# A change to a kernel

A Trainium2 kernel in Tile. Each change is traced through the code before it is run; then its result is given, and at the end why.

## The inputs

From the reference program:

~~~python
D_MODEL = 1024
BATCH = 1
SEQ = 1024
DEPTH = 2
CTX_LEN = 256
GRID_W = 64
N_MIXERS = 3
MIXER_POOL = 0
MIXER_ATTN = 1
MIXER_RET = 2
POOL_WINDOWS = (2, 4, 8, 16)
POOL_GROUP = D_MODEL // 4
ATTN_HEADS = 8
ATTN_KV_HEADS = 2
ATTN_HEAD_DIM = D_MODEL // ATTN_HEADS
ATTN_GROUP = ATTN_HEADS // ATTN_KV_HEADS
Q_BLOCK = 128
ROPE_THETA = 10000.0
RET_HEADS = 4
RET_DK = D_MODEL // RET_HEADS
RET_DV = 2 * D_MODEL // RET_HEADS
RET_CHUNK = 128
D_FF = 2816
CONV_WIDTH = 3
EPS = 1e-6
kernel_name = 'hybrid_pool_gqa_retention_convffn_dit'
_drawn_inputs = setup_inputs
def setup_inputs(seed: int = 0) -> dict:
    key = jax.random.key(seed)
    ks = jax.random.split(key, 22)
    n_pool, n_attn, n_ret = _layer_counts()
    d = D_MODEL
    def nrm(k, shape):
        return jax.random.normal(k, shape, jnp.float32)
    def w(k, shape, fan_in, gain=1.0):
        return nrm(k, shape) * (gain * fan_in ** -0.5)
    def ones_noise(k, shape):
        return 1.0 + 0.05 * nrm(k, shape)
    decay_base = jnp.asarray(np.log(2.0 ** (5 + np.arange(RET_HEADS)) - 1.0).astype(np.float32))
    return {
        'x': nrm(ks[0], (BATCH, SEQ, d)),
        'c': nrm(ks[1], (BATCH, d)),
        'ctx': nrm(ks[2], (BATCH, CTX_LEN, d)),
        'c_ctx': nrm(ks[3], (d,)),
        'ada_w': w(ks[4], (DEPTH, d, 6 * d), d, 0.5),
        'ada_b': 0.01 * nrm(ks[5], (DEPTH, 6 * d)),
        'norm_w': ones_noise(ks[6], (DEPTH, 2, d)),
        'pool_w': w(ks[7], (n_pool, 4, POOL_GROUP, POOL_GROUP), POOL_GROUP),
        'pool_b': 0.01 * nrm(ks[8], (n_pool, d)),
        'pool_scale': ones_noise(ks[9], (n_pool, d)),
        'attn_w_qkv': w(ks[10], (n_attn, d, (ATTN_HEADS + 2 * ATTN_KV_HEADS) * ATTN_HEAD_DIM), d),
        'attn_q_gain': ones_noise(ks[11], (n_attn, ATTN_HEAD_DIM)),
        'attn_k_gain': ones_noise(ks[12], (n_attn, ATTN_HEAD_DIM)),
        'attn_w_o': w(ks[13], (n_attn, ATTN_HEADS * ATTN_HEAD_DIM, d), ATTN_HEADS * ATTN_HEAD_DIM),
        'ret_w_in': w(ks[14], (n_ret, d, 2 * RET_HEADS * RET_DK + 2 * RET_HEADS * RET_DV), d),
        'ret_decay_logit': decay_base[None, None, :] + 0.1 * nrm(ks[15], (n_ret, 2, RET_HEADS)),
        'ret_gn_w': ones_noise(ks[16], (n_ret, RET_HEADS * RET_DV)),
        'ret_w_out': w(ks[17], (n_ret, RET_HEADS * RET_DV, d), RET_HEADS * RET_DV),
        'ffn_w_up': w(ks[18], (DEPTH, d, 2 * D_FF), d),
        'ffn_conv_w': w(ks[19], (DEPTH, CONV_WIDTH, 2 * D_FF), CONV_WIDTH),
        'ffn_conv_b': 0.01 * nrm(ks[20], (DEPTH, 2 * D_FF)),
        'ffn_w_down': w(ks[21], (DEPTH, D_FF, d), D_FF),
    }
def setup_inputs(seed=0):
    import zlib
    import numpy as np
    out = dict(_drawn_inputs(seed))
    spreads = {}
    factors = {'ctx': 8.0,
     'c_ctx': 3.441,
     'ada_b': 3.839,
     'pool_b': 8.0,
     'pool_scale': 3.914,
     'attn_q_gain': 8.0,
     'attn_k_gain': 8.0,
     'ffn_conv_b': 8.0}
    for name, (base, spread) in spreads.items():
        noise = np.random.default_rng([zlib.crc32(name.encode()), seed]).standard_normal(out[name].shape)
        drawn = base * np.exp(spread * noise) if base else spread * noise
        out[name] = __import__('jax').numpy.asarray(drawn.astype(out[name].dtype))
    for name, factor in factors.items():
        out[name] = (out[name] * factor).astype(out[name].dtype)
    return out
~~~

## The kernel

This version passes the check below. Parts that the changes do not touch are left out, as marked.

~~~python
from contextlib import ExitStack
import numpy as np
import concourse.bass as bass
import concourse.tile as tile
from concourse import mybir
from concourse.masks import make_identity
from concourse._compat import with_exitstack
F32 = mybir.dt.float32
F32R = mybir.dt.float32r
AF = mybir.ActivationFunctionType
ALU = mybir.AluOpType
AX = mybir.AxisListType
# ... lines 13 to 16 left out
KT = D // P
LAT = 1024
# ... lines 19 to 22 left out
DFF = 2816
NJ = DFF // P
# ... lines 25 to 64 left out
def backbone(ctx: ExitStack, tc: tile.TileContext, io, out: bass.AP):
    nc = tc.nc
    x_in = io["x"].rearrange("b s d -> (b s) d")
    ctx_in = io["ctx"].rearrange("b s d -> (b s) d")
    ada_w = io["ada_w"]
    dram = ctx.enter_context(tc.tile_pool(name="dram", bufs=1, space=DRAM))
    x1_d = dram.tile([TOK, D], F32, name="x1_d")
    x2_d = dram.tile([LAT, D], F32, name="x2_d")
    g0_d = [dram.tile([P, TOK], F32, name=f"g0_d{j}") for j in range(NJ)]
    sg0_d = [dram.tile([2, P, LAT], F32, name=f"sg0_d{f}") for f in range(NJ // 2)]
    tw0_d = [dram.tile([2, P, D], F32, name=f"tw0_d{f}") for f in range(NJ // 2)]
# ... lines 76 to 78 left out
    cp = ctx.enter_context(tc.tile_pool(name="const", bufs=1))
    pp = ctx.enter_context(tc.tile_pool(name="psum", bufs=1, space=PSUM))
# ... lines 81 to 84 left out
    conv = [cp.tile([P, 4, 2 * NJ], F32, name=f"conv{l}") for l in range(2)]
# ... lines 86 to 95 left out
    def at(kb, *shape, r=False):
        n, o = int(np.prod(shape)), int(round(kb * 1024))
        key = o, n, r
        if key not in placed:
            placed[key] = nc.alloc_sbuf_tensor_at(
                f"a{o}_{n}{'r' if r else ''}", [P, n], F32R if r else F32, offset=arena0 + o).ap()
        v = placed[key]
        if len(shape) == 2:
            v = v.rearrange("p (a b) -> p a b", b=shape[1])
        elif len(shape) == 3:
            v = v.rearrange("p (a b c) -> p a b c", b=shape[1], c=shape[2])
        return v
# ... lines 108 to 113 left out
    def bank(b):
        return psum[:, b * 512 : (b + 1) * 512]
# ... lines 116 to 127 left out
    def split(hi, lo, src, lo_eng=None):
        nc.scalar.copy(hi, src)
        (lo_eng or nc.gpsimd).tensor_tensor(out=lo, in0=src, in1=hi.bitcast(F32), op=ALU.subtract)
    def mm3(ps, lh, ll, rh, rl, first, last, shared=False):
        nc.tensor.matmul(ps, lh, rh, start=first, stop=False, skip_group_check=shared)
        nc.tensor.matmul(ps, lh, rl, start=False, stop=False, skip_group_check=shared)
        nc.tensor.matmul(ps, ll, rh, start=False, stop=last, skip_group_check=shared)
# ... lines 135 to 176 left out
    def row_mm(ps, src, s, first, groups=range(4)):
# ... lines 178 to 247 left out
        wt, k, ps = loaded.pop(n), n % KT, bank(7)[:, 0:256]
# ... lines 249 to 300 left out
    def window(kt, o, n):
        g = kt // 2
# ... lines 303 to 312 left out
        ps = one()
        for q, (i, a, b, sh) in enumerate(parts):
            nc.tensor.matmul(ps[:, a - o : b - o], tm(i, kt * P, (kt + 1) * P), scaled[i][:, a + sh : b + sh],
                             start=q == 0, stop=q == len(parts) - 1, skip_group_check=True)
        hi, lo = (d[:, o : o + n] for d in dts[kt])
        split(hi, lo, ps[:, 0:n], nc.vector)
    def fold_scale(s, kt):
        g, b = divmod(kt, 2)
        hi, lo, a = pwl[s][0][:, g, b], pwl[s][1][:, g, b], mod[:, 0, 1, s, kt : kt + 1]
        nc.scalar.activation(hi, pwr[:, g, b], AF.Copy, scale=a)
        nc.vector.scalar_tensor_tensor(out=lo, in0=pwr[:, g, b], scalar=a, in1=hi.bitcast(F32),
# ... lines 324 to 330 left out
        row_parts(x, at(141, 256, r=True), at(142, 256), gate_t)
# ... lines 332 to 335 left out
    def mix(i):
        s = int(i >= NLT)
        ps = pairs()
        for g in range(4):
            for b in range(2):
                hi, lo = (d[:, i * P : (i + 1) * P] for d in dts[2 * g + b])
                mm3(ps[:, g * 256 : (g + 1) * 256], hi, lo, pwl[s][0][:, g, b], pwl[s][1][:, g, b], b == 0,
# ... lines 343 to 370 left out
        row_parts(x, at(129, 256, r=True), at(130, 256), bias_t)
    def bias_in(s):
        ps = psum[:, 4 * 512 : 6 * 512]
# ... lines 374 to 407 left out
    for kt in range(KT):
        on(12.8 + 1.4 * kt, lambda kt=kt: window(kt, 0, 512))
        on(28 + 1.8 * kt, lambda kt=kt: window(kt, 512, 512))
        on(41 + 0.7 * kt, lambda kt=kt: window(kt, LAT, CTX))
# ... lines 412 to 421 left out
        on(t + 1.3, lambda u=u, q=q: ada_turn(u, bank(6)))
    on(arrive(7) + 1.5, lambda: scale_cols(0, 0, 2))
    for s in range(2):
        for kt in range(KT):
            on((33.5, 50)[s] + 0.4 * kt, lambda s=s, kt=kt: fold_scale(s, kt))
    t = arrive(23) + 1.5
    on(t, shift_a)
    on(t + 4, lambda: shift_b(bank(6)))
    on(t + 6, *(lambda s=s: bias_in(s) for s in range(2)))
    on(t + 8, rows_load2)
    on(72, rows_in2)
    on(arrive(31) + 1.5, lambda: scale_cols(0, 1, 2))
    for n, i in enumerate((0, 1, 8, 9, 2, 3, 4, 5, 6, 7)):
        t = 48 + 3.5 * n
        on(t, lambda i=i: mix(i))
        t = max(t + 3, 53 + 2.4 * n)
        on(t, lambda i=i: mix_out(i, nc.gpsimd))
        if i not in EARLY:
            on(t + 0.1, lambda i=i: square2(i), lambda i=i: keep(i))
    for n, i in enumerate((8, 9, 0, 1)):
        on(70 + 0.3 * n, lambda i=i: add_bias(i, nc.vector), lambda i=i: keep(i), lambda i=i: square2(i))
    on(71.5, lambda: rstd_of(8, 10))
    on(71.6, lambda: norm2(8, True), lambda: norm2(9, True))
    on(73, lambda: rstd_of(0, 4))
    on(73.1, *(lambda i=i: norm2(i, True) for i in range(4)))
    h2 = {0: (at(0, KT, 512, r=True), at(16, KT, 512, r=True)),
          512: (at(32, KT, 512, r=True), at(48, KT, 512, r=True)),
          LAT: (at(64, KT, CTX, r=True), at(72, KT, CTX, r=True))}
    hfr = Ring(at(120 + q, CTX) for q in range(4))
    T3 = 0.648
    def hl(kb, *shape):
        n = int(np.prod(shape)) / 256
        return at(kb, *shape, r=True), at(kb + n, *shape, r=True)
    def play(pe, acts):
        acts = sorted(acts, key=lambda a: a[0])
        t = n = 0
        for dur, fn in pe:
            while n < len(acts) and acts[n][0] <= t + 1e-6:
                acts[n][1]()
                n += 1
            fn()
            t += dur
        for _, fn in acts[n:]:
            fn()
    def span(pe):
        return sum(d for d, _ in pe)
    NH2, HC = NJ // 2, 512
    def tt2(o, x, y, op):
        return lambda: nc.vector.tensor_tensor(out=o, in0=x, in1=y, op=op)
    def sums_load(src, dst):
        nc.sync.dma_start(dst.rearrange("p a b -> p (a b)"), src)
    def kept(dst, wa, wb):
        return [lambda q=q, w=w: nc.sync.dma_start(dst[q], w.rearrange("p a b -> p (a b)")) for q, w in enumerate((wa, wb))]
    def units_sums(dst, wa, wb, swap=False):
        (a11, a21), (a12, a22) = ((w[:, swap], w[:, 1 - swap]) for w in (wa, wb))
        return [tt2(a22, a21, a22, ALU.add), tt2(a21, a11, a21, ALU.subtract), tt2(a11, a22, a11, ALU.subtract),
                tt2(a12, a12, a11, ALU.subtract)], kept(dst, wa, wb)
    def weights_sums(dst, wa, wb):
        b11, b12, b21, b22 = wa[:, 0], wa[:, 1], wb[:, 0], wb[:, 1]
        return [tt2(b11, b12, b11, ALU.subtract), tt2(b12, b22, b12, ALU.subtract), tt2(b22, b22, b11, ALU.subtract),
                tt2(b21, b21, b22, ALU.subtract)], kept(dst, wa, wb)
    def side_sums(w_dn, g_d, tw_d, sg_d, swap):
        r = [([w_dn[f], w_dn[f + NH2]], lambda wa, wb, f=f: weights_sums(tw_d[f], wa, wb)) for f in range(NH2)]
        u = [([g_d[f][:, 0:LAT], g_d[f + NH2][:, 0:LAT]], lambda wa, wb, f=f: units_sums(sg_d[f], wa, wb, swap)) for f in range(NH2)]
        return r[:-1] + u + r[-1:]
    HK = KT // 2
    last = NJ - 1
    co = LAT
    w_up0 = io["ffn_w_up"][0].rearrange("(k p) f -> p k f", p=P)
    feat0 = {0: at(176, KT, 512), 512: at(192, KT, 512)}
    flo0 = {0: at(176, KT, 512, r=True), 512: at(192, KT, 512, r=True)}
    t_f32 = (feat0[0][:, :HK], feat0[512][:, HK:], feat0[512][:, :HK], feat0[0][:, HK:])
    t_sp = [(at(o, HK, 512, r=True), lo) for o, lo in
# ... lines 495 to 501 stand in the diff
    OPS = ("a11", "s2", "a12", "s1", "s3", "s4", "a21", "a22")
    place = {(j, op): slots[((0, 1, 8, 9), (2, 3, 4, 5))[j][n]] for j in range(2) for n, op in enumerate(PLAIN)}
    place.update({(j, op): slots[(8 * (j - 2) + n) % 10] for j in range(2, NJ) for n, op in enumerate(OPS)})
    sfa, sfb = at(128, HK, P), at(130, HK, P)
    s1c0, vsum0, rsum0 = [at(52, 512), at(132, 512)], at(48, 512), at(50, 512)
    cs0, csc = (at(32, LAT), at(36, LAT)), (at(134, CTX), at(135, CTX))
    cs_early = at(112, LAT), at(116, LAT)
    wr0 = {}
    def w0_load(j):
        for part in range(2):
            wr0[j, part] = at(raw_kb[2 * (j % 2) + part], KT, P)
            c = part * DFF + j * P
            nc.sync.dma_start(wr0[j, part], w_up0[:, :, c : c + P])
    def w0_make(j, op):
        g, v = wr0[j, 0], wr0[j, 1]
        a11, a12, a21, a22 = g[:, :HK], g[:, HK:], v[:, :HK], v[:, HK:]
        def tt(o, x, y, f):
            nc.gpsimd.tensor_tensor(out=o, in0=x, in1=y, op=f)
        src = {"a11": a11, "a12": a12, "a21": a21, "a22": a22, "s1": sfa, "s2": sfb, "s3": sfa, "s4": sfb}[op]
        if op == "s2":
            tt(sfa, a21, a22, ALU.add)
            tt(sfb, sfa, a11, ALU.subtract)
        elif op == "s3":
            tt(sfa, a11, a21, ALU.subtract)
        elif op == "s4":
            tt(sfb, a12, sfb, ALU.subtract)
        split(*place[j, op], src)
    STEP = {1: "a11", 2: "a12", 3: "s4", 4: "a22", 5: "s1", 6: "s2", 7: "s3", "Ga": "a11", "Gb": "a12", "Va": "a21", "Vb": "a22"}
    def banks0(j):
        g = 2 * (j % 2)
        return {1: g, 2: g, 6: 6, 5: 6, 3: g + 1, 7: 4, 4: 4}
    def ctx_ps(j, value):
        if j > 1:
            return bank(7)[:, CTX * value : CTX * value + CTX]
        return bank(((6, 2), (4, 5))[j][value])[:, 0:CTX]
    def step0(j, p):
        wh, wl = place[j, STEP[p]]
        if isinstance(p, int):
            (xhi, xlo), ps, first, n = x0[p], bank(banks0(j)[p]), p in (1, 6, 3, 7), 512
        else:
            q = int(p[1] == "b")
            (xhi, xlo), n, first = half_of(co, q), CTX, not q
            ps = ctx_ps(j, p[0] == "V")
        last_ = isinstance(p, int) or not first
        def mm(k):
            mm3(ps, wh[:, k], wl[:, k], xhi[:, k], xlo[:, k], first and not k, last_ and k == HK - 1, True)
        return [(T3 * n / 512, lambda k=k: mm(k)) for k in range(HK)]
    def plain0(j, half, o):
        ps = bank(((0, 4), (2, 6))[j][half] + o // 512)
        def mm(k):
            wh, wl = place[j, PLAIN[2 * half + k // HK]]
            mm3(ps, wh[:, k % HK], wl[:, k % HK], h2[o][0][:, k], h2[o][1][:, k], not k, k == KT - 1)
        return [(T3, lambda k=k: mm(k)) for k in range(KT)]
    def plus(out_, ps, other):
        nc.vector.tensor_tensor(out=out_, in0=ps, in1=other, op=ALU.add)
    def conv_ops(l, j, half, dst, src, n):
        cv, f = conv[l], half * NJ + j
        def ident():
            nc.scalar.activation(dst, src, AF.Identity, scale=cv[:, 1, f : f + 1], bias=cv[:, 3, f : f + 1])
        def tap(t):
            d = t - 1
            lo, hi = max(0, -d), min(n, n - d)
            nc.vector.scalar_tensor_tensor(out=dst[:, lo:hi], in0=src[:, lo + d : hi + d], scalar=cv[:, t, f : f + 1],
                                           in1=dst[:, lo:hi], op0=ALU.mult, op1=ALU.add)
        r = [ident, lambda: tap(0), lambda: tap(2)]
        return r if half else r + [lambda: nc.scalar.activation(dst, dst, AF.Silu)]
    def timed(t, gaps, fns):
        return [(t + g, fn) for g, fn in zip(gaps, fns)]
    def gated(j, c0, c1, a):
        n = c0.shape[1]
        nc.vector.tensor_tensor(out=c1, in0=c0, in1=c1, op=ALU.mult)
        nc.sync.dma_start(g0_d[j][:, a : a + n], c1)
    def ctx_acts(j, tg, tv):
        r = timed(tg, (0.1, 0.6, 1.0, 1.5), conv_ops(0, j, 0, csc[0], ctx_ps(j, 0), CTX))
        r += timed(tv, (0.1, 0.6, 1.0), conv_ops(0, j, 1, csc[1], ctx_ps(j, 1), CTX))
        return r + [(tv + 1.6, lambda: gated(j, *csc, LAT))]
    def lat_acts(j, t12, t21, tg, silu=3.8):
        g, v = 1024 * (j % 2), (6 if j == 1 else 4) * 512
        cs = cs0 if j else cs_early
        r = timed(t12, (0.8, 1.8, 2.8, silu), conv_ops(0, j, 0, cs[0], psum[:, g : g + LAT], LAT))
        r += timed(t21, (0.9, 1.9, 2.9), conv_ops(0, j, 1, cs[1], psum[:, v : v + LAT], LAT))
        return r + [(tg, lambda: gated(j, *cs, 0))]
    def up0_acts(j, end):
        b = banks0(j)
        b0, b1, bx, b2, b3 = (bank(n) for n in (b[1], b[3], 6, 4, 5))
        t12 = max(end[j, 3], end[j, 5] + 0.75) + 0.05
        t21 = max(end[j, 4] + 0.05, t12 + 2.85)
        tg = max(t21 + 4.1, end.get((j + 1, 6), 0) + 0.1)
        sums = [
            (end[j, 1] - 0.06, lambda: nc.scalar.copy(s1c0[j % 2], b0)),
            (end[j, 6], lambda: plus(vsum0, bx, s1c0[j % 2])),
            (end[j, 5], lambda: plus(rsum0, bx, s1c0[j % 2])),
            (end[j, 7], lambda: plus(b3, b2, rsum0)),
# ... lines 595 to 601 stand in the diff
                wr0[j, p] = at(raw_kb[2 * (j % 2) + p], KT, P)
                c = p * DFF + j * P
                nc.sync.dma_start(wr0[j, p], w_up0[:, :, c : c + P])
            queue((j, p), raw_kb[2 * (j % 2) + p], fn)
    queue_up(0)
    for n in range(5 * KT, 6 * KT):
        queue_ada(n, raw_kb[(n + 2) % 4])
    queue_up(1)
    queue_up(2)
    pump()
    def made(j, ops, free=()):
        for op in ops:
            w0_make(j, op)
        for p in free:
            pump((j, p))
    on(83, lambda: made(0, ("a11", "a12"), (0,)))
    on(84, lambda: made(0, ("a21", "a22"), (1,)))
    for _, _, fn in sorted(todo, key=lambda e: e[:2]):
        fn()
    def turn_h2(o, kt, pt):
        n = 512 if o < LAT else CTX
        a = o // P
        for q in range(n // P):
            nc.tensor.transpose(pt[:, q * P : (q + 1) * P], xh2[a + q][:, kt * P : (kt + 1) * P], ident)
        s = 0 if o < LAT else 1
        sc, sh = mod[:, 0, 4, s, kt : kt + 1], mod[:, 0, 3, s, kt : kt + 1]
        hi, lo = (h[:, kt] for h in h2[o])
        f = feat0[o][:, kt] if o < LAT else hfr()
        if kt % 2 and o < LAT:
            nc.scalar.activation(f, pt[:, 0:n], AF.Identity, scale=sc, bias=sh)
        else:
            nc.vector.tensor_scalar(out=f, in0=pt[:, 0:n], scalar1=sc, scalar2=sh, op0=ALU.mult, op1=ALU.add)
        nc.scalar.activation(hi, pt[:, 0:n], AF.Identity, scale=sc, bias=sh)
        eng = nc.vector if kt % 2 else nc.gpsimd
        eng.tensor_tensor(out=lo, in0=f, in1=hi.bitcast(F32), op=ALU.subtract)
    def ada_last(k):
        ada_mm(5 * KT + k)
        if k == KT - 1:
            ada_row(at(144, 256))
    def t0_subs(q):
        b11, b21 = feat0[0][:, q], feat0[0][:, HK + q]
        b12, b22 = feat0[512][:, q], feat0[512][:, HK + q]
        for o, x, y in ((b11, b12, b11), (b12, b22, b12), (b22, b22, b11), (b21, b21, b22)):
            nc.vector.tensor_tensor(out=o, in0=x, in1=y, op=ALU.subtract)
    def t0_hi(m):
        nc.scalar.copy(t_sp[m][0], t_f32[m])
    def t0_lo(m):
        nc.vector.tensor_tensor(out=t_sp[m][1], in0=t_f32[m], in1=t_sp[m][0].bitcast(F32), op=ALU.subtract)
    t3 = Ring(bank(b) for b in (1, 3, 5))
    turns = [(0.22, lambda kt=kt: turn_h2(co, kt, t3())) for kt in range(KT)]
    turns += [(0.44, lambda kt=kt, o=o: turn_h2(o, kt, t3())) for o in (0, 512) for kt in range(KT)]
    ada5 = [(0.5, lambda k=k: ada_last(k)) for k in range(KT)]
    ada5_rows = [(0.2, lambda: ada_turn(5, bank(7)[:, 256:512])), (0.1, lambda: to_row(mod[:, 0, 5], 2, 0, bank(7), at(145, P)))]
    pe, end, use = turns[:3], {}, {}
# ... lines 656 to 671 left out
    for p in ("Ga", "Va", "Gb", "Vb"):
# ... lines 673 to 688 left out
    for p in ("Ga", "Va", "Gb", "Vb"):
        put(step0(1, p), 1, p)
    order = [(j, p) for j in range(2, last) for p in (1, 6, 2, "Ga", "Gb", 5, 7, 3, "Va", 4, "Vb")]
    order += [(last, p) for p in (1, 6, 2, "Ga", "Gb", 5, 7, "Va", "Vb", 3, 4)]
    for j, p in order:
        put(step0(j, p), j, p)
    acts = [(1, lambda: rstd_of(4, NLT))] + [(2, lambda i=i: norm2(i, i > 5)) for i in range(4, NLT)]
    acts += [(t_man, lambda: ctx.enter_context(tc.manual_schedule()))]
    acts += [(t_lat + 0.01 * q, lambda q=q: t0_subs(q)) for q in range(HK)]
    acts += [(t_lat + 2 + n, lambda m=m: t0_hi(m)) for n, m in enumerate((1, 0, 2, 3))]
    acts += [(t_lat + 6 + n, lambda m=m: t0_lo(m)) for n, m in enumerate((1, 0, 2, 3))]
    for j, t in ((0, end0), (1, end1)):
        acts += ctx_acts(j, end[j, "Gb"], end[j, "Vb"]) + lat_acts(j, t - 0.7 + 1.3 * j, t - 0.7, t + 4 + 6 * j, 3.8 + 4.5 * j)
    acts += [(t_raw + 0.1 * n, lambda op=op: w0_make(1, op)) for n, op in enumerate(PLAIN)]
    t_made = 0
    for j in range(2, NJ):
# ... lines 705 to 712 left out
    for j in range(2, NJ):
# ... lines 714 to 716 left out
    def sums0_acts(n, t_load, t_make, gap, t_keep, wab=sum0):
        rows_, make = sums0[n]
        fns, stores = make(*wab)
        r = [(t_load + 0.01 * q, lambda r=r, w=w: sums_load(r, w)) for q, (r, w) in enumerate(zip(rows_, wab))]
        return r + [(t_make + gap * m, fn) for m, fn in enumerate(fns)] + [(t_keep + 0.1 * q, fn) for q, fn in enumerate(stores)]
    for j in range(3, NJ):
        acts += sums0_acts(j - 3, end[j - 1, 7] + 0.1, end[j, 6] + 0.15, 0.01, end[j, 6] + 7)
# ... lines 724 to 726 left out
    seq0 = [("ctx", f) for f in range(NJ)] + [(p, f) for p in PRODUCTS for f in range(NH2)]
    def units_at(g_d, sg_d, first):
        h = [slice(o, o + HC) for o in (first, HC - first)]
        k = [slice(HC * (q ^ (first > 0)), HC * (q ^ (first > 0)) + HC) for q in range(2)]
# ... lines 731 to 733 left out
    def weights_at(w_dn, tw_d):
        a, b = slice(0, HC), slice(HC, D)
# ... lines 736 to 738 left out
    G0_AT, W0_AT = units_at(g0_d, sg0_d, HC), weights_at(w_dn0, tw0_d)
# ... lines 740 to 742 left out
    wgd0 = Ring((hl(a, HC), hl(b, HC)) for a, b in ((64, 68), (112, 116), (88, 92), (120, 124), (80, 84)))
    x0_in, t0_out = Ring(at(o, HC) for o in (76, 78, 128, 130)), Ring(at(o, HC) for o in (142, 144))
    g2rows = [at(72, D), at(56, D)]
    d0_raw, d0 = {}, {}
    def d0_load(n, parts=(0, 1)):
        if n < len(seq0):
            p, f = seq0[n]
            ctx_ = p == "ctx"
            if 0 in parts:
                r = raw()
                d0_raw[n] = [r, None] if ctx_ else [r[:, 0:HC], r[:, HC:D]]
# ... lines 754 to 758 left out
    def d0_split(n):
        if n < len(seq0):
            w, u = d0_raw.pop(n)
            ws, gs = (wdc(), gdc()) if seq0[n][0] == "ctx" else wgd0()
            split(*gs, u, nc.vector)
            split(*ws, w, nc.vector if seq0[n][0] == "ctx" and n > 3 else None)
# ... lines 765 to 768 left out
    def d0_item(n, a):
        p, f = seq0[n]
        def mm():
            (wh, wl), (gh, gl) = d0[n]
            if p == "ctx":
                t, c = a // 2 * P, a % 2 * HC
                mm3(bank(BX[a]), gh[:, t : t + P], gl[:, t : t + P], wh[:, c : c + HC], wl[:, c : c + HC], f == 0, f == last, True)
            else:
                mm3(bank(BANKS0[p][a]), gh[:, a * P : (a + 1) * P], gl[:, a * P : (a + 1) * P], wh, wl,
                    p in (1, 6, 5) and f == 0, f == NH2 - 1, True)
        return (T3, mm)
    xin0 = {}
    def x0_get(i, half):
        xin0[i, half] = x0_in()
        nc.sync.dma_start(xin0[i, half], x1_d[i * P : (i + 1) * P, half * HC : (half + 1) * HC])
    def cut0(i, half):
        return tm(i, half * HC, (half + 1) * HC), g2rows[int(i >= NLT)][:, half * HC : (half + 1) * HC]
# ... lines 786 to 808 left out
    def ada_load(n):
        u, k = ada_list[n]
        nc.sync.dma_start(ada_row1(n), ada_w[1, k * P : (k + 1) * P, u * D : (u + 1) * D])
    def ada_next(n):
        ahead = 6 if n < ADA0 else 2
        if n + ahead < (ADA0 if n < ADA0 else len(ada_list)):
            ada_load(n + ahead)
    def ada_pe(n, b):
        u, k = ada_list[n]
        for j in range(4):
            nc.tensor.matmul(bank(b)[32 * j : 32 * j + 32, 0:256], c_t[:, k], ada_row1(n)[:, j * 256 : (j + 1) * 256],
                             start=k == 0, stop=k == KT - 1, tile_position=(0, 32 * j))
        ada_next(n)
# ... lines 822 to 833 left out
    def ada_cols(u, row, pt, streams):
        ptv = turned_rows(row, pt)
        bias = adab[1][:, u * 8 : u * 8 + 8].rearrange("p (j b) -> p b j", b=2)
        for s in range(streams):
            nc.vector.tensor_tensor(out=mod[:, 1, u, s].rearrange("p (j b) -> p b j", b=2), in0=ptv[:, :, :, s],
                                    in1=bias, op=ALU.add)
        if u in (1, 4):
            scale_cols(1, u // 3, streams)
    def ada_reduce(u):
# ... lines 843 to 850 left out
        r = [add_up, lambda: ada_cols(u, row, small(), 1)]
# ... lines 852 to 871 left out
    def wq_split(cg, q, eng=None):
        hi, lo = (w[:, 2 * q : 2 * q + 2] for w in wq[cg])
        split(hi, lo, wraws.pop((cg, q)), eng)
# ... lines 875 to 882 left out
    def turn_half(i, l, sub, hf, xh, f, pt, on_act=False):
# ... lines 884 to 886 left out
        for q in range(4):
            kt = 4 * hf + q
            o, sc, sh = (f[:, kt * P : (kt + 1) * P], mod[:, l, 3 * sub + 1, s, kt : kt + 1],
                         mod[:, l, 3 * sub, s, kt : kt + 1])
# ... lines 891 to 895 left out
    def turn_tile(i, l, sub, xh, f, hi, lo, banks, on_act=False):
        for hf in range(2):
            turn_half(i, l, sub, hf, xh, f, banks(), on_act)
        split(hi, lo, f.rearrange("p (k t) -> p k t", k=KT))
# ... lines 900 to 916 left out
    def project(i, cg, bank_=None):
        hh, hlo = h1s[i % 2]
        wh, wl = wq[cg]
        qk = qks[i % 2]
        ps = []
        def mm(k):
            if not k:
                ps.append(mmb() if bank_ is None else bank_)
            mm3(ps[0], hh[:, k], hlo[:, k], wh[:, k], wl[:, k], k == 0, k == KT - 1)
# ... lines 926 to 931 left out
        return [(T3, lambda k=k: mm(k)) for k in range(KT)] + [(0, evac)]
# ... lines 933 to 970 left out
        def step(x, y, op):
            return lambda: dve.tensor_tensor(out=x, in0=x, in1=y, op=op)
        return [sines, step(x2b, cosv, ALU.mult), step(x1b, cosv, ALU.mult),
                step(x1b, tv[:, 1], ALU.subtract), step(x2b, tv[:, 0], ALU.add)]
    def turn_q(i, banks, halves=(0, 1)):
        for hf in halves:
            pt = banks()
            for q in range(4):
                nc.tensor.transpose(pt[:, q * P : (q + 1) * P], qks[i % 2][:, 4 * hf + q], ident)
            nc.scalar.copy(tm(i, hf * 512, (hf + 1) * 512), pt)
    def turn_k(i, pt=None):
        pt = tp() if pt is None else pt
        for q in range(KVH):
            nc.tensor.transpose(pt[:, q * P : (q + 1) * P], qks[i % 2][:, HEADS + q], ident)
        kv_ = pt[:, 0 : KVH * P].rearrange("p (h t) -> p h t", h=KVH)
        split(kth[:, :, i * P : (i + 1) * P], ktl[:, :, i * P : (i + 1) * P], kv_, nc.vector)
    nc.vector.tensor_scalar(out=gain[:, 0], in0=gain[:, 0], scalar1=HD ** -0.5, scalar2=None, op0=ALU.mult)
    def shape_acts(i, which, *times):
        return [(t, lambda p=p: shape_qk(i, which, p)) for p, t in enumerate(times[: 3 if i < NLT else 2])]
    base = span(pe)
    acts += [(made_at[last - 1 + n // 2] + 0.01 + 0.01 * n, lambda n=n: d0_load(n, (0,))) for n in range(4)]
    acts += [(end[last, 6 + n // 2] + 0.01 * n, lambda n=n: d0_load(n, (1,))) for n in range(4)]
    t = max(end[last, 7] + 0.1, made_at[last] + 0.1)
# ... lines 994 to 1000 stand in the diff
    TAIL, ahead_, ndone = 4, 2, {}
    tail_n = len(seq0) - TAIL
    for n, (p, f) in enumerate(seq0[:tail_n]):
        t = span(pe)
        acts.append((t + 2.7 * (n == 1), lambda k=n + ahead_: d0_next(k)))
        if n in (NJ - 1, tail_n - 3):
            acts.append((t + 1.3, lambda k=n + ahead_ + 1: d0_next(k)))
            ahead_ += 1
        if n == tail_n - 2:
            pe += prep_items(8, t01)
        if n == 1:
            pe += [d0_item(q, a) for a2 in range(2) for q in range(2) for a in (2 * a2, 2 * a2 + 1)]
        elif n:
            pe += [d0_item(n, a) for a in range(4)]
        if f == (last if p == "ctx" else NH2 - 1):
            ndone[p] = span(pe)
    pe += prep_items(9, t01)
    tail = span(pe)
    between = [project(8, 2, bank(6)) + prep_items(0, t01), project(9, 2, bank(7)), [], []]
    for a in range(4):
        pe += [d0_item(n, a) for n in range(tail_n, len(seq0))]
        acts.append((span(pe) + 0.05, lambda a=a: last0_out(a)))
        pe += between[a]
    for q in range(4):
        i, half = 8 + q // 2, q % 2
        acts += [(ndone["ctx"] - 8, lambda i=i, half=half: x0_get(i, half)),
                 (ndone["ctx"] + 0.05 + 2.6 * q, lambda i=i, half=half, b=BX[q]: d0_out(i, half, b))]
    for a in range(4):
        lo, hi, d = a, 4 + a, 2.6 * a + 0.05
        acts += [
            (ndone[1] + 0.05, lambda a=a, lo=lo: nc.scalar.copy(tm(lo, 0, HC), bank(BANKS0[1][a]))),
            (ndone[6] + d, lambda a=a, lo=lo, hi=hi: plus(tm(hi, HC, D), bank(BANKS0[6][a]), tm(lo, 0, HC))),
            (ndone[2] - 8, lambda hi=hi: x0_get(hi, 0)),
            (ndone[2] + d, lambda a=a, hi=hi: d0_out(hi, 0, BANKS0[2][a])),
            (ndone[7] + d, lambda a=a, lo=lo: plus(tm(lo, HC, D), bank(BANKS0[7][a]), tm(lo, 0, HC))),
            (ndone[2] + 14, lambda hi=hi: x0_get(hi, 1)),
            (ndone[2] + 18.5 + d / 2, lambda hi=hi: u20_out(hi)),
            (ndone[5] - 8, lambda lo=lo: x0_get(lo, 1)),
            (ndone[5] + d, lambda a=a, lo=lo: d0_out(lo, 1, BANKS0[5][a], True)),
            (ndone[4] - 8, lambda lo=lo: x0_get(lo, 0)),
            (ndone[4] + 0.05 + 2.2 * a, lambda a=a, lo=lo: d0_out(lo, 0, BANKS0[4][a], True)),
# ... lines 1042 to 1053 stand in the diff
    acts += [(ndone[1] + 4 + 0.1 * q, lambda q=q: wq_load(2, q)) for q in range(4)]
    acts += [(ndone[1] + 10 + 8 * q, lambda q=q: wq_split(2, q)) for q in range(4)]
    acts += [(ndone[5] + 10, lambda: prep_a(8)), (ndone[5] + 13, lambda: prep_s(8)), (ndone[5] + 17, lambda: prep_a(9)), (ndone[5] + 20, lambda: prep_s(9)),
             (tail + 1, lambda: prep_a(0)), (tail + 4, lambda: prep_s(0)), (tail + 13, lambda: prep_a(1)), (tail + 17, lambda: prep_s(1))]
    acts += [(tail + 0.1 * q, lambda q=q: wq_load(0, q)) for q in range(4)]
    acts += [(tail + 4.5 + 3.6 * q, lambda q=q: (wq_split(0, q), wq_load(1, q))) for q in range(4)]
    base = span(pe)
    acts += [(base + 0.5 + 1.5 * q, lambda q=q: wq_split(1, q, nc.vector if q % 2 else None)) for q in range(4)]
    acts += shape_acts(8, "k", tail + 9.5, tail + 12, 0) + [(base - 3, lambda: rope_in(0))]
    acts += shape_acts(9, "k", base + 0.3, base + 2, 0)
    for i in range(NLT - 1):
        body = project(i, 2)
        if i > 1:
            body += [(0.9, lambda i=i: turn_q(i - 2, tp))]
        if i == 0:
            body.insert(5, (0.2, lambda: turn_k(8)))
        if i == 1:
            body.insert(5, (0.2, lambda: turn_k(0)))
        body += prep_items(i + 1, tp) + project(i, 0)
        if i == 0:
            body += [(0.2, lambda: turn_k(9))]
        body += project(i, 1)
        acts += [(base + 16, lambda i=i: rope_in(i + 1))]
        acts += shape_acts(i, "k", base + (7.5 if i else 5.45), base + 9.5, base + 10)
        if i + 2 < NLT:
            acts += [(base + 7.2, lambda i=i: prep_a(i + 2)), (base + 10.5, lambda i=i: prep_s(i + 2))]
        end = base + span(body)
# ... lines 1081 to 1084 left out
        base += span(body)
# ... lines 1086 to 1099 left out
    def score(u, h):
# ... lines 1101 to 1104 left out
        for o, n in parts:
            mm3(psum[:, par * TOK + o : par * TOK + o + n], qh[:, h], ql[:, h],
# ... lines 1107 to 1127 left out
    def pv(n):
# ... lines 1129 to 1131 left out
        mm3(bank(7), vh[:, k, kv * HD : (kv + 1) * HD], vl[:, k, kv * HD : (kv + 1) * HD], ph, pl, k == 0, k == NT - 1)
# ... lines 1133 to 1143 left out
    TS, TT = 2.5 * T3, 0.44
# ... lines 1145 to 1154 left out
    acts += shape_acts(i7, "k", base + 5.3, base + 6.5, base + 7)
    acts += [(base + 6, lambda: q_split(0)), (base + 11.5, lambda: q_split(1)), (base + 16.7, lambda: shape_qk(i7, "q", 0))]
    acts += [(base + 18.5, lambda: v_split(8)), (base + 25, lambda: v_split(0, nc.vector)), (base + 27.5, lambda: v_split(2, nc.vector))]
# ... lines 1158 to 1173 left out
    for q in range(2):
        ada_load(ADA0 + q)
# ... lines 1176 to 1180 left out
    for n, t in zip(range(ADA0, len(ada_list)), slots):
# ... lines 1182 to 1185 left out
        sums = ada_reduce(u) if k == KT - 1 else ()
        for m, fn in enumerate(sums):
# ... lines 1188 to 1224 left out
    h3 = {0: (at(112, KT, 512, r=True), at(0, KT, 512, r=True)), 512: (at(16, KT, 512, r=True), at(152, KT, 512, r=True))}
# ... lines 1226 to 1228 left out
    def out_half(i, half):
        oh, ol = osp[i % 2]
        ps = mmb()
        c = half * 512
        for k in range(KT):
            mm3(ps, oh[:, k], ol[:, k], woh[:, k, c : c + 512], wol[:, k, c : c + 512], k == 0, k == KT - 1)
# ... lines 1235 to 1238 left out
    def turn3(i):
        f = tm(i)
        for hf in range(2):
            turn_half(i, 1, 1, hf, xh_, f, tp())
        hi, lo = (h[:, :, (i % 4) * P : (i % 4 + 1) * P] for h in h3[i // 4 * 512])
        if i == NLT - 2:
            late_lo.append(lambda: nc.vector.tensor_tensor(
                out=lo, in0=f.rearrange("p (k t) -> p k t", k=KT), in1=hi.bitcast(F32), op=ALU.subtract))
            nc.scalar.copy(hi, f.rearrange("p (k t) -> p k t", k=KT))
        else:
            split(hi, lo, f.rearrange("p (k t) -> p k t", k=KT), nc.vector if i == NLT - 1 else None)
    HK = KT // 2
    g_d = [dram.tile([P, LAT], F32, name=f"g_d{j}") for j in range(NJ)]
    sg_d = [dram.tile([2, P, LAT], F32, name=f"sg_d{f}") for f in range(NJ // 2)]
    tw_d = [dram.tile([2, P, D], F32, name=f"tw_d{f}") for f in range(NJ // 2)]
    w_up1 = io["ffn_w_up"][1].rearrange("(k p) f -> p k f", p=P)
    raws = Ring(at(o, D) for o in (168, 172, 208, 212))
    sf_early, sf_late, sf_gate = ([at(o, HK, P) for o in q] for q in ((172, 174, 144, 146), (128, 130, 108, 110), (188, 130, 108, 110)))
    gate_w = [hl(16, KT, P), hl(152, KT, P)]
    gate_early = [tuple(at(o, KT, P, r=True) for o in q) for q in ((108, 128), (136, 168))]
    value_early = hl(96, KT, P)
    sum_w = [[hl(o, HK, P) for o in (96, 100, 104, 136, 196)], [hl(o, HK, P) for o in (200, 148, 132, 180, 176)]]
    s1c = [at(140, 512), at(142, 512)]
    vsum, rsum = at(144, 512), at(146, 512)
    cs1 = (at(188, LAT), at(192, LAT))
# ... lines 1264 to 1270 stand in the diff
        for part in range(2):
            wraw[j, part] = raws().rearrange("p (k f) -> p k f", k=KT)
            c = part * DFF + j * P
            nc.sync.dma_start(wraw[j, part], w_up1[:, :, c : c + P])
    def sf_of(j):
        return sf_early if j == 1 else sf_late if j < 4 else sf_gate
    gate_third = at(136, KT, P, r=True), at(104, KT, P, r=True)
    sum_third = [hl(o, HK, P) for o in (96, 100, 16, 20, 196)]
    def gate_of(j):
        return gate_early[j] if j < 2 else gate_third if j == 2 else gate_w[j % 2]
    def sums_of(j):
        return sum_third if j == 2 else sum_w[j % 2]
    def w_sums(j):
        g, v = wraw[j, 0], wraw[j, 1]
        sf = sf_of(j)
        a11, a12, a21, a22 = g[:, :HK], g[:, HK:], v[:, :HK], v[:, HK:]
        def op(o, x, y, f):
            return lambda: nc.gpsimd.tensor_tensor(out=sf[o], in0=x, in1=y, op=f)
        return [op(0, a21, a22, ALU.add), op(1, sf[0], a11, ALU.subtract), op(2, a11, a21, ALU.subtract),
                op(3, a12, sf[1], ALU.subtract)]
    def split_parts(j, which):
        (hi, lo), src = (gate_of(j), wraw[j, 0]) if which == 5 else (
            sums_of(j)[which], sf_of(j)[which] if which < 4 else wraw[j, 1][:, HK:])
        return (lambda: nc.scalar.copy(hi, src),
                lambda: nc.gpsimd.tensor_tensor(out=lo, in0=src, in1=hi.bitcast(F32), op=ALU.subtract))
    def w_split(j, which):
        if which == 5:
            split(*gate_of(j), wraw[j, 0])
        else:
            split(*sums_of(j)[which], sf_of(j)[which] if which < 4 else wraw[j, 1][:, HK:])
# ... lines 1301 to 1303 left out
    def product(j, p):
        gw = gate_of(j)
        wh, wl = {1: tuple(w[:, :HK] for w in gw), 2: tuple(w[:, HK:] for w in gw), 3: sums_of(j)[3],
                  4: sums_of(j)[4], 5: sums_of(j)[0], 6: sums_of(j)[1], 7: sums_of(j)[2]}[p]
        xhi, xlo = xs[p]
        ps, first = bank(banks_of(j)[p]), p in (1, 6, 3, 7)
        def mm(k):
            mm3(ps, wh[:, k], wl[:, k], xhi[:, k], xlo[:, k], first and not k, k == HK - 1, True)
        return [(T3, lambda k=k: mm(k)) for k in range(HK)]
    def plain(half, o):
        wh, wl = (gate_early[0], value_early)[half]
        ps = bank((0, 4)[half] + o // 512)
        return [(T3, lambda k=k: mm3(ps, wh[:, k], wl[:, k], h3[o][0][:, k], h3[o][1][:, k], not k, k == KT - 1))
# ... lines 1317 to 1319 left out
    def up_acts(j, end):
# ... lines 1321 to 1323 left out
        def ident(half):
            f = half * NJ + j
            src = psum[:, b[1] * 512 : (b[1] + 2) * 512] if half == 0 else psum[:, 4 * 512 : 6 * 512]
            nc.scalar.activation(cs1[half], src, AF.Identity, scale=cv[:, 1, f : f + 1], bias=cv[:, 3, f : f + 1])
        def tap(half, t):
            f = half * NJ + j
            o = (b[1] if half == 0 else 4) * 512
            d = t - 1
            lo, hi = max(0, -d), min(LAT, LAT - d)
            c = cs1[half]
            nc.vector.scalar_tensor_tensor(
                out=c[:, lo:hi], in0=psum[:, o + lo + d : o + hi + d], scalar=cv[:, t, f : f + 1], in1=c[:, lo:hi],
                op0=ALU.mult, op1=ALU.add)
        def conv_of(t12, t21, tg):
            return [
                (t12 + 0.8, lambda: ident(0)), (t12 + 1.8, lambda: tap(0, 0)), (t12 + 2.8, lambda: tap(0, 2)),
                (max(t12 + 3.8, end.get((j + 1, 1), 0) + 0.15 if j else 0), lambda: nc.scalar.activation(cs1[0], cs1[0], AF.Silu)),
                (t21 + 0.9, lambda: ident(1)), (t21 + 1.9, lambda: tap(1, 0)), (t21 + 2.9, lambda: tap(1, 2)),
                (tg, lambda: nc.vector.tensor_tensor(out=cs1[1], in0=cs1[0], in1=cs1[1], op=ALU.mult)),
                (tg + 1.3, lambda: nc.sync.dma_start(g_d[j], cs1[1])),
# ... lines 1344 to 1348 left out
        t12 = max(end[j, 3], end[j, 5] + 0.75, end[j, 7]) + 0.05
        t21 = max(end[j, 4] + 0.05, t12 + 2.85)
        tg = max(t21 + 4.1, end.get((j + 1, 6), 0) + 0.1 if j > 1 else 0)
        return [
# ... lines 1353 to 1356 left out
            (t12, lambda: plus(b1, b1, rsum)),
            (t21, lambda: plus(b2, b2, vsum)),
        ] + conv_of(t12, t21, tg)
    def t_op(m, part, eng):
        q = slice(0, 3) if part == 0 else slice(3, 4)
        view = [t.rearrange("p k (q t) -> p q k t", t=P)[:, q] for t in tfs]
        b11, b12 = feat[:, 0:4, :HK][:, q], feat[:, 4:8, :HK][:, q]
        b21, b22 = feat[:, 0:4, HK:][:, q], feat[:, 4:8, HK:][:, q]
# ... lines 1365 to 1397 left out
    order += [(j, p) for j in range(3, NJ) for p in (1, 6, 2, 5, 7, 3, 4)]
    end = {}
    pe = plain(0, 0) + product(1, 1)
    pe.insert(10, (0.9, lambda: turn3(NLT - 1)))
    end[1, 1] = span(pe)
    pe += plain(1, 0)
    pe += product(1, 2)
    end[1, 2] = span(pe)
# ... lines 1406 to 1411 left out
        end[j, p] = span(pe)
    acts = [(2, lambda: w_split(1, 1)), (4, lambda: t_op(0, 0, nc.vector)), (8, lambda: w_split(1, 2))]
# ... lines 1414 to 1420 left out
    for j in range(NJ):
        acts += up_acts(j, end)
    for j in range(2, NJ):
        t = end[j - 2, 4]
        acts += [(t + 0.1, lambda j=j: w_load(j + 1))] if j + 1 < NJ else []
# ... lines 1426 to 1431 left out
        else:
            hi, lo = ([lambda j=j, w=w, h=h: split_parts(j, w)[h]() for w in range(6)] for h in range(2))
            sums = [lambda j=j, q=q: w_sums(j)[q]() for q in range(4)]
            tg, tn = end[j - 1, 6] + 0.3, end[j, 1]
            acts += [(t - 1.4, hi[5]), (t - 0.5, lo[5]), (t + 0.06, hi[4]), (t + 0.07, lo[4]),
                     (tg, sums[0]), (tg + 1.3, hi[0]), (tg + 1.31, sums[1]), (tg + 2.6, hi[1]), (tg + 2.61, lo[0]),
                     (tg + 3.9, lo[1]), (tg + 5.2, sums[2]), (tg + 6.5, sums[3]),
                     (tn + 0.05, hi[2]), (tn + 0.06, hi[3]), (tn + 0.07, lo[2]), (tn + 0.08, lo[3])]
    w_dn = io["ffn_w_down"][1].rearrange("(f p) c -> f p c", p=P)
    sum_a, sum_b = at(184, 2, HC), at(204, 2, HC)
    G_AT, W_AT = units_at(g_d, sg_d, 0), weights_at(w_dn, tw_d)
    base = span(pe)
    sums1 = side_sums(w_dn, g_d, tw_d, sg_d, False)
    for j in range(3, NJ):
# ... lines 1446 to 1450 left out
    for n, m in enumerate((2, 0, 1)):
        rows_, make = sums1[NJ - 3 + m]
        wab = [at(o, 2, HC) for o in ((64, 68), (72, 76), (80, 84))[n]]
        t = (base - 4.5, base - 4.4, base + 10)[n]
        acts += [(t + 0.01 * q, lambda r=r, w=w: sums_load(r, w)) for q, (r, w) in enumerate(zip(rows_, wab))]
        fns, stores = make(*wab)
        t = base + (8.2, 13.8, 20.2)[n]
# ... lines 1458 to 1460 left out
    wd_raw, g_raw = (Ring(at(o + 2 * q, HC) for q in range(4)) for o in (168, 208))
    wd_sp = Ring(hl(o, HC) for o in (16, 96, 104, 48, 52, 32))
    g_sp = Ring(hl(o, HC) for o in (20, 100, 136, 196, 56, 60, 36))
    p1_s, u2_s, u3_s = at(0, 4, HC), at(8, 4, HC), at(112, 4, HC)
    x_in3, stage = Ring(at(64 + 2 * q, HC) for q in range(8)), Ring(at(80 + 2 * q, HC) for q in range(8))
# ... lines 1466 to 1480 left out
    def dn_mm(n, a):
        (wh, wl), (gh, gl) = dn[n]
        p, f = seq[n]
        mm3(bank(BANKS[p][a]), gh[:, a * P : (a + 1) * P], gl[:, a * P : (a + 1) * P], wh, wl,
            p in (1, 6, 5) and f == 0, f == NH2 - 1, True)
    xin = {}
    def x_get(i, half):
        xin[i, half] = x_in3()
        nc.sync.dma_start(xin[i, half], x2_d[i * P : (i + 1) * P, half * HC : (half + 1) * HC])
    def dn_store(i, half, o):
        nc.sync.dma_start(out[0, i * P : (i + 1) * P, half * HC : (half + 1) * HC], o)
    def dn_out(a, half, row, other=None):
        i = 4 * row + a
        ps, o, g2 = bank(BANKS[{(0, 0): 2, (1, 1): 5, (1, 0): 4}[row, half]][a]), stage(), g2r[:, half * HC : (half + 1) * HC]
# ... lines 1495 to 1501 left out
    def u2_out(a):
        u2 = u2_s[:, a]
        nc.vector.tensor_tensor(out=u2, in0=u2, in1=g2r[:, HC:D], op=ALU.mult)
        nc.vector.tensor_tensor(out=u2, in0=u2, in1=xin[a, 1], op=ALU.add)
    def last_out(a):
        o = stage()
        nc.vector.tensor_tensor(out=o, in0=bank(BANKS[3][a]), in1=g2r[:, HC:D], op=ALU.mult)
        nc.vector.tensor_tensor(out=o, in0=o, in1=u2_s[:, a], op=ALU.add)
        dn_store(a, 1, o)
    early = end[NJ - 2, 4]
# ... lines 1512 to 1514 left out
    acts += [(base - 1, lambda: dn_split(2)), (base - 0.9, lambda: dn_load(6)), (base - 3, lambda: row_in(g2r, 3))]
    AHEAD, TAIL = 3, 4
    done = {}
    for n, (p, f) in enumerate(seq):
        t = span(pe)
        if n < len(seq) - TAIL:
# ... lines 1521 to 1524 left out
            pe += [(T3, lambda n=n, a=a: dn_mm(n, a)) for a in range(4)]
# ... lines 1526 to 1528 left out
    for a in range(4):
        pe += [(T3, lambda n=n, a=a: dn_mm(n, a)) for n in range(len(seq) - TAIL, len(seq))]
# ... lines 1531 to 1549 left out
_INS = ["x", "c", "ctx", "c_ctx", "ada_w", "ada_b", "norm_w", "pool_w", "pool_b", "pool_scale",
# ... lines 1551 to 1568 left out
~~~

## The check

Each version is built for the chip and then run in the instruction-level simulator with its race detector on. The run must end, and the outputs must be finite and agree with the reference within bounds. A version can fail by a data race, a semaphore race, a deadlock, NaN or inf, wrong values, a read of memory that it has not written, or a refusal by the build. The simulator fills memory that was never written with NaN and refuses most reads of bytes that still belong to an earlier tile. Tile gives a tile its slot at its first write; tiles of one tag take their slots in the order in which the code first writes them, while other ready work may be reordered; a deadlock over slots is found when the kernel is built.

## Change 1, to the kernel above

~~~diff
--- before.py
+++ after.py
@@ -495,7 +495,7 @@
             zip((136, 104, 144, 96), (flo0[0][:, :HK], flo0[512][:, HK:], flo0[512][:, :HK], flo0[0][:, HK:]))]
     def half_of(o, q):
         return tuple(h[:, q * HK : (q + 1) * HK] for h in h2[o])
-    x0 = {1: half_of(0, 0), 2: half_of(0, 1), 3: half_of(512, 1), 5: t_sp[0], 6: t_sp[1], 7: t_sp[2], 4: t_sp[3]}
+    x0 = {1: half_of(0, 0), 2: half_of(0, 1), 3: (at(40, HK, 512, r=True), at(56, HK, 512, r=True)), 5: t_sp[0], 6: t_sp[1], 7: t_sp[2], 4: t_sp[3]}
     slots = [(at(o, HK, P, r=True), at(o + 2, HK, P, r=True)) for o in (152, 156, 80, 84, 88, 92, 120, 124, 208, 212)]
     sum0 = at(112, 2, HC), at(116, 2, HC)
     PLAIN = ("a11", "a12", "a21", "a22")
@@ -595,7 +595,7 @@
             (t12, lambda: plus(b1, b1, rsum0)),
             (t21, lambda: plus(b2, b2, vsum0)),
         ]
-        return sums + lat_acts(j, t12, t21, tg) + ctx_acts(j, max(end[j, "Gb"], end[j, 5] - 0.5), end[j, "Vb"])
+        return sums + lat_acts(j, t12, t21, tg) + ctx_acts(j, end[j, "Gb"], end[j, "Vb"])
     def queue_up(j):
         for p in range(2):
             def fn(p=p):
@@ -994,7 +994,7 @@
     acts += [(t + 1.5 * n, lambda n=n: d0_next(n)) for n in range(2)]
     raw.n = 0
     acts += [(base + 0.3, lambda: row_in(g2rows[1], 1)), (base + 0.2, lambda: row_in(g2rows[0], 0))]
-    acts += [(base + 13 + 8 * q, lambda q=q: ada_load(q)) for q in range(6)]
+    acts += [(base + 22 * 4 * T3 - 17 + 4.2 * q, lambda q=q: ada_load(q)) for q in range(6)]
     ada_ops = {u: [lambda n=n: ada_op(n) for n, e in enumerate(ada_list) if e[0] == u] for u in range(2, 6)}
     t01 = Ring((bank(0), bank(1)))
     tp = Ring(bank(b) for b in (6, 7, 5))
@@ -1042,12 +1042,12 @@
         ]
     for n in range(3):
         t = base + 8 + 16 * n
-        acts += sums0_acts(NJ - 3 + n, t, t + 9.5, 0.9, t + 13.5, [at(o, 2, HC) for o in ((96, 100), (104, 144))[n % 2]])
+        acts += sums0_acts(NJ - 3 + n, t, t + 13, 0.9, t + 17, [at(o, 2, HC) for o in ((96, 100), (104, 144))[n % 2]])
     row1 = at(108, 256)
-    for u, n0, t, b in ((0, 0, ndone["ctx"] + 8, 0), (1, 2 * KT, ndone[2] + 9, 2)):
-        acts += [(t + 1.5 * k, lambda n=n0 + k, b=b: ada_pe(n, b)) for k in range(KT)]
-        acts += [(t + 11.4, lambda b=b: nc.vector.tensor_copy(row1, bank(b)[:, 0:256])),
-                 (t + 13.5, lambda u=u, b=b: ada_cols(u, row1, bank(b)[:, 256:512], 2))]
+    for u, n0, t, gap, b in ((0, 0, ndone["ctx"] + 4, 2.9, 0), (1, 2 * KT, ndone[2] + 7, 2, 2)):
+        acts += [(t + gap * k, lambda n=n0 + k, b=b: ada_pe(n, b)) for k in range(KT)]
+        acts += [(t + gap * 7 + 0.9, lambda b=b: nc.vector.tensor_copy(row1, bank(b)[:, 0:256])),
+                 (t + gap * 7 + 2.6, lambda u=u, b=b: ada_cols(u, row1, bank(b)[:, 256:512], 2))]
     acts += [(ndone[1] + 3 + 6.5 * n, op) for n, op in enumerate(ada_ops[2])]
     small.items = [bank(3)]
     acts += [(ndone[2] + 10 + 4.5 * n, fn) for n, fn in enumerate(ada_reduce(2))]
@@ -1264,7 +1264,7 @@
     tfs = [at(40 + 16 * m, HK, 512) for m in range(4)]
     tsp = [(at(32 + 16 * m, HK, 512, r=True), at(40 + 16 * m, HK, 512, r=True)) for m in range(4)]
     feat = tm_lat.rearrange("p i (k t) -> p i k t", k=KT)
-    xs = {1: tuple(h[:, :HK] for h in h3[0]), 2: tuple(h[:, HK:] for h in h3[0]), 3: tuple(h[:, HK:] for h in h3[512]),
+    xs = {1: tuple(h[:, :HK] for h in h3[0]), 2: tuple(h[:, HK:] for h in h3[0]), 3: (at(24, HK, 512, r=True), at(160, HK, 512, r=True)),
           5: tsp[0], 6: tsp[1], 7: tsp[2], 4: tsp[3]}
     wraw = {}
     def w_load(j):
~~~

### Trace

1. The diff, hunk by hunk.
   - a) `x0[3]` changes from `half_of(512, 1)` to `at(40, HK, 512, r=True), at(56, HK, 512, r=True)` (SBUF operand of product 3, layer 0).
   - b) In `up0_acts`, the gate half of `ctx_acts` starts at `end[j, "Gb"]`, not at the maximum with `end[j, 5] - 0.5` (`csc[0]`, bank 7).
   - c) Six `ada_load` calls move from `base + 13 + 8q` to `base + 22*4*T3 - 17 + 4.2q` (`ada_row1` rows).
   - d) The last three layer-0 sums are made and kept 3.5 later (SBUF 96 to 108 and 144 to 148, DRAM `sg0_d`, `tw0_d`).
   - e) `ada_pe` for u = 0 and u = 1 starts earlier with wider gaps (banks 0 and 2, `row1`).
   - f) `xs[3]` becomes `at(24, ...)`, `at(160, ...)` (layer 1).

2. Bytes of a). `h2[512]` is `(at(32, KT, 512), at(48, KT, 512))`. One k slice is 512 * 4 = 2 KiB, so a tensor is 16 KiB and the slice `HK:` starts 8 KiB in. The high half is 40 to 48 KiB and the low half 56 to 64 KiB. The new views have n = 4 * 512 = 2048 fp32, 8 KiB, at 40 and 56. The bytes and the k order are identical (k = 0 is h2's k = 4), and the dtype is still F32R.

3. Does the new name lose its writer? `turn_h2(512, kt, ...)` writes `h2[512][0][:, kt]` and `[1][:, kt]` for kt = 4..7, and the reads now go through other allocations. The kernel already relies on ordering between overlapping allocations: `vsum0 = at(48, 512)` and `cs0[0] = at(32, LAT)` reuse the bytes of `h2[512]`, which `plain0` read under the large name. These are fixed addresses under different names, so the dependency must follow addresses. The read of 40 to 48 overlaps the write to 32 to 48 and is ordered behind it in trace order. The turns stand in `pe` before the products.

4. Does anyone overwrite those bytes while product 3 runs up to j = 21? `cs0` covers 32 to 40, `vsum0` 48 to 50, `rsum0` 50 to 52, `s1c0[0]` 52 to 54. None reaches 40 to 48 or 56 to 64. `g2rows[1]` at 56 to 60 is loaded at `base + 0.3`, after the last product 3, as before; its overlap with `at(56, ...)` is an address overlap too. This place closes.

5. Bytes of f). `h3[512]` is `(at(16, KT, 512), at(152, KT, 512))`. The slice `HK:` gives 24 to 32 and 160 to 168, exactly the new addresses. `gate_w[0] = hl(16, KT, P)` covers 16 to 24 and `gate_w[1] = hl(152, KT, P)` covers 152 to 160, both beside the new views. `sum_third` at 16 and 20 also ends at 24. The writer is `turn3` through `h3[i // 4 * 512]`, traced before product 3, apart from `late_lo`, whose place is in omitted lines and unchanged. It closes by the same overlap.

6. Change b), j = 2. The order is 1, 6, 2, Ga, Gb, 5, 7, 3, Va, 4, Vb. Gb ends before 5, and the identity is issued at `end["Gb"] + 0.1`. `play` issues an action only once its time is at most t, so Gb's four `mm` calls are already traced. The bank 7 gate columns 0 to 255 are complete. Va then starts with its first flag on columns 256 to 511. The Trainium skill's PSUM page says that clears the bank's bits and not the data, and G accumulates no more.

7. Is `csc[0]` still in use from j - 1? `gated(j - 1, *csc, LAT)` is at `end[j-1, "Vb"] + 1.6`. From there to `end[j, "Gb"]` the PE spends 3 * 4 * 0.648 + 2 * 4 * 0.324 = 10.4, so the new identity at about +10.5 follows. For j = 21, Va and Vb come after 7 and the gate part is still earlier. ScalarE waits for Gb and for the earlier `gated(j - 1)`, and nothing before Gb waits for this action, so no cycle appears.

8. Change c). 22 * 4 * T3 = 57.02, the context phase's length: n = 1 adds eight items, n = 0 none, the other 20 add four each, 88 in all. Thus `ndone["ctx"] = base + 57.02`. Loads fall at base + 40.0, 44.2, ..., 61.0. `ada_pe(0)` is at base + 61.02, so rows 0 to 4 are loaded.

9. Row 5 ties with `ada_pe(0)` up to rounding. If `ada_pe(0)` is first, it reads row 0 and then loads row 6; row 5 is loaded next and is read only at k = 5, at 61.0 + 14.5 = 75.5. Either order gives every row its load before its read. `ada_row1` is in omitted lines, but it is indexed by n, so the order of loads does not alter addresses. The rows are occupied later than before, never earlier.

10. Change d). n = 0: load 8, make 21 to 23.7, keep 25. n = 1: load 24, make 37, keep 41. n = 2: load 40, make 53 to 55.7, keep 57.0 and 57.1. The n = 2 load into 96 and 100 follows keep 25.1. n = 1 uses 144 to 148 until 41.1, and `t0_out` at 144 is first used after base + 57. `row1` at 108 begins where 104 to 108 ends.

11. Readers of the DRAM sums: `sums0` items 19, 20, 21 are units f = 9, units f = 10 and weights f = 10. The earliest possible f = 10 product item is ten items, about 26, past base + 57, with loads seven items ahead, near 65. Stores at 57.1 are traced earlier.

12. Change e), u = 0. Starts are ndone + 4 to + 24.3, copy at + 25.2, columns at + 26.9. Product 1 lasts 11 * 4 * T3 = 28.5, so bank 0 is released before the next product, at +28.5. Copy and columns both follow the eighth `ada_pe`.

13. Does the earlier start hit unread results? `d0_out` reads `BX[q]` at + 0.05, 2.65, 5.25, 7.85, and `ada_pe` now starts at + 4 instead of + 8. Only bank 0 at q = 2 or 3 would be overwritten. `BX` is omitted. Banks of the last up pass (j = 21) are 2, 3, 4, 5, 6, 7, which leaves 0 and 1 free to start the context product, and n = 1 runs a = 0, 1 first. Bank 0 early in `BX` fits, so no printed line shows an overwrite.

14. u = 1 starts at `ndone[2] + 7` on bank 2, while `d0_out` of `BANKS0[2]` runs at + 0.05 to + 7.85. Only position 3 would collide, and `BANKS0` is omitted. It ends at + 23.6 against + 22.5, inside the 28.5 of the following product. n = 15 of u = 2 is at `ndone[1] + 48.5`. A reordering with n = 16 would still load before reading, as in step 9.

15. Weighing: the byte-identical views are sound. The riskiest access is the earlier `ada_pe` in banks 0 and 2, whose deciding tables are unseen; the early positions suggested in step 13 would put each bank's evacuation ahead of it. The forecast is a pass, with wrong values as the residual risk.

Verdict before the run: it passes the check (chance of passing: 79 in 100).

### Result

The version read memory that it had not written, or went out of bounds.

~~~text
RuntimeError: Attempt to read data for sbuf tensor a40960_2048r_257 (id: 110) accessed memory that's potentially conflicting with
  - a32768_4096r_241 (line 100, id: 94)
~~~

## Trying a fix

The message says that a read through `a40960_2048r_257` (id 110) touches bytes that belong to `a32768_4096r_241` (id 94). Line 100, the allocation in `at`, goes with id 94. 40960 is 40 KiB and 2048 is 4 * 512: the new `x0[3]` high view. 32768 and 4096 are 32 KiB and 8 * 512: the high tensor of `h2[512]`. `turn_h2` writes 32 to 48 KiB through the latter; product 3 in `step0` then reads 40 to 48 through a tensor that nothing has written since. Equal bytes do not pass ownership on; step 3's reused buffers, such as `vsum0`, are written under their new names before they are read. The repair must read through the tensor that was written, so `x0[3]` takes `half_of(512, 1)` again. `xs[3]` has the same slip at 24 and 160, against `turn3`'s writes through `h3[512]`. A copy into the new tensors would only add work.

~~~diff
--- before.py
+++ after.py
@@ -496,5 +496,5 @@
     def half_of(o, q):
         return tuple(h[:, q * HK : (q + 1) * HK] for h in h2[o])
-    x0 = {1: half_of(0, 0), 2: half_of(0, 1), 3: (at(40, HK, 512, r=True), at(56, HK, 512, r=True)), 5: t_sp[0], 6: t_sp[1], 7: t_sp[2], 4: t_sp[3]}
+    x0 = {1: half_of(0, 0), 2: half_of(0, 1), 3: half_of(512, 1), 5: t_sp[0], 6: t_sp[1], 7: t_sp[2], 4: t_sp[3]}
     slots = [(at(o, HK, P, r=True), at(o + 2, HK, P, r=True)) for o in (152, 156, 80, 84, 88, 92, 120, 124, 208, 212)]
     sum0 = at(112, 2, HC), at(116, 2, HC)
@@ -1265,5 +1265,5 @@
     tsp = [(at(32 + 16 * m, HK, 512, r=True), at(40 + 16 * m, HK, 512, r=True)) for m in range(4)]
     feat = tm_lat.rearrange("p i (k t) -> p i k t", k=KT)
-    xs = {1: tuple(h[:, :HK] for h in h3[0]), 2: tuple(h[:, HK:] for h in h3[0]), 3: (at(24, HK, 512, r=True), at(160, HK, 512, r=True)),
+    xs = {1: tuple(h[:, :HK] for h in h3[0]), 2: tuple(h[:, HK:] for h in h3[0]), 3: tuple(h[:, HK:] for h in h3[512]),
           5: tsp[0], 6: tsp[1], 7: tsp[2], 4: tsp[3]}
     wraw = {}
~~~

Both product 3 operands are again slices of the tensors that `turn_h2` and `turn3` write, so neither layer reads through an unwritten name, and no SBUF space is added. All the timing moves of the change stay. The first stop may have hidden a fault in them: the earlier `ada_pe` in banks 0 and 2, or the later sums in 96 to 108 and 144 to 148, next to tables in left-out lines. The printed order speaks for a pass. Chance of passing: 80 in 100.

The patched version passed the check.

The run confirms that reading product 3 through `half_of(512, 1)` and the `h3[512]` slices cures the ownership fault. Given up are the new views of `x0[3]` and `xs[3]`, so hunks a) and f) are gone. The timing moves b) to e) pass together, and no run tested one of them, or the `xs[3]` slip, alone. The patched version was not run on a chip.

## Why change 1 failed

The deciding rule comes from the check: most reads are refused while their bytes belong to another tensor, even at the same address. `at` makes one tensor for each `(o, n, r)`, so a shorter view at an equal address is a second tensor. Before the change, `half_of` sliced the very tensors that `turn_h2` wrote.

A chip would likely not be harmed (not run). It addresses bytes, not names, and `plain0` likely reads all of `h2[512]` on TensorE before product 3; its calls are in left-out lines. The Trainium skill's TensorE page keeps matmuls in program order, and `xhi` and `xlo` are moving operands, not early-loaded weights. This covers only the wait for the writers; the later overwrite of 56 to 60 KiB by `g2rows[1]` must still wait for product 3. At the two operands the patch leaves the bytes as they were in the refused version, and there it meets the ownership rule of the check.

The trace in hindsight. Step 3 asked the right question and closed it wrongly: "so the dependency must follow addresses". Ordering by address was taken to imply permission to read. Its examples show overwriting across names, not reading data that another name wrote.

Step 5 repeats the error ("closes by the same overlap"). That second fault was likely next (not run alone); the patched version removes it too. Step 15, "byte-identical views are sound", fails with them.

Step 9 also ends wrongly: "never earlier" holds for the six moved loads, but `ada_pe` itself loads ahead through `ada_next`, likely by six rows here, since `ADA0` is set in left-out lines. For u = 0 its calls k = 0, 1 and 2 now come at + 4, + 6.9 and + 9.8 instead of + 8, + 9.5 and + 11, so rows 6 to 8 are then loaded earlier than before. For u = 1 the calls k = 0 to 3 also come earlier, at + 7, + 9, + 11 and + 13 instead of + 9, + 10.5, + 12 and + 13.5, and with them any load that they make. The patched version keeps this and passes. The intervals in steps 2 and 8 recount correctly; the 10.4 of step 7 is right when counted from `end[j-1, "Vb"]`, not from the gate product 1.6 later.

To carry over. When a change replaces a slice of a fixed-address tensor with a fresh allocation at the same bytes, check that the producer writes through that very allocation. Overlaps elsewhere that write before they read do not show that a read across names is accepted.
